# A change to a kernel

A Trainium2 kernel in raw Bass. Each change is traced through the code before it is run; then its result is given, and at the end why.

## The inputs

From the reference program:

~~~python
D_MODEL = 1024
BATCH = 1
SEQ = 256
DEPTH = 2
CTX_LEN = 256
GRID_W = 64
GLA_HEADS = 4
GLA_DK = 64
GLA_DV = 128
GLA_KW = GLA_HEADS * GLA_DK
GLA_VW = GLA_HEADS * GLA_DV
DECAY_RANK = 16
GATE_NORMALIZER = 16.0
CHUNK = 64
CONV_CH = D_MODEL - GLA_VW
CONV_K = 3
MIX_W = GLA_VW + CONV_CH
PROJ_SIZES = (GLA_KW, GLA_KW, GLA_VW, GLA_VW, DECAY_RANK, DECAY_RANK, CONV_CH, CONV_CH, CONV_CH)
PROJ_W = sum(PROJ_SIZES)
D_FF = 2816
N_EXPERTS = 8
TOP_K = 2
D_FF_EXPERT = 3584
N_DENSE = (DEPTH + 1) // 2
N_MOE = DEPTH // 2
EPS = 1e-6
kernel_name = "hybrid_gla_shortconv_moe_dit"
_drawn_inputs = setup_inputs
def setup_inputs(seed: int = 0) -> dict:
    key = jax.random.key(seed)
    ks = iter(jax.random.split(key, 32))
    nrm = lambda shape, scale: jax.random.normal(next(ks), shape, jnp.float32) * scale
    gain = lambda shape: 1.0 + nrm(shape, 0.02)
    d = D_MODEL
    return {
        "x": nrm((BATCH, SEQ, d), 1.0),
        "c": nrm((BATCH, d), 1.0),
        "ctx": nrm((BATCH, CTX_LEN, d), 1.0),
        "c_ctx": nrm((d,), 1.0),
        "w_mod": nrm((DEPTH, d, 6 * d), d ** -0.5),
        "b_mod": nrm((DEPTH, 6 * d), 0.02),
        "g_mix_pre": gain((DEPTH, d)),
        "g_mix_post": gain((DEPTH, d)),
        "w_in": nrm((DEPTH, d, PROJ_W), d ** -0.5),
        "w_decay": nrm((DEPTH, 2, DECAY_RANK, GLA_KW), DECAY_RANK ** -0.5),
        "b_decay": nrm((DEPTH, 2, GLA_KW), 0.5),
        "gla_norm": gain((DEPTH, GLA_DV)),
        "conv_w": nrm((DEPTH, CONV_K, CONV_CH), CONV_K ** -0.5),
        "w_out": nrm((DEPTH, MIX_W, d), MIX_W ** -0.5),
        "g_ffn_pre": gain((DEPTH, d)),
        "g_ffn_post": gain((DEPTH, d)),
        "w1": nrm((N_DENSE, d, D_FF), d ** -0.5),
        "w3": nrm((N_DENSE, d, D_FF), d ** -0.5),
        "w2": nrm((N_DENSE, D_FF, d), D_FF ** -0.5),
        "w_router": nrm((N_MOE, d, N_EXPERTS), d ** -0.5),
        "e_w1": nrm((N_MOE, N_EXPERTS, d, D_FF_EXPERT), d ** -0.5),
        "e_w3": nrm((N_MOE, N_EXPERTS, d, D_FF_EXPERT), d ** -0.5),
        "e_w2": nrm((N_MOE, N_EXPERTS, D_FF_EXPERT, d), D_FF_EXPERT ** -0.5),
    }
def setup_inputs(seed=0):
    import zlib
    import numpy as np
    out = dict(_drawn_inputs(seed))
    spreads = {}
    factors = {'gla_norm': 4.047}
    for name, (base, spread) in spreads.items():
        noise = np.random.default_rng([zlib.crc32(name.encode()), seed]).standard_normal(out[name].shape)
        drawn = base * np.exp(spread * noise) if base else spread * noise
        out[name] = __import__('jax').numpy.asarray(drawn.astype(out[name].dtype))
    for name, factor in factors.items():
        out[name] = (out[name] * factor).astype(out[name].dtype)
    return out
~~~

## The kernel

This version passes the check below. Parts that the changes do not touch are left out, as marked.

~~~python
from contextlib import ExitStack
import numpy as np
import concourse.bass as bass
from concourse import mybir
F32 = mybir.dt.float32
BF16 = mybir.dt.bfloat16
F32R = mybir.dt.float32r
I32 = mybir.dt.int32
U8 = mybir.dt.uint8
ALU = mybir.AluOpType
ACT = mybir.ActivationFunctionType
LOG_AND_EXP = "natural_log_exp_and_others"
AX_X = mybir.AxisListType.X
P = 128
D = 1024
KD = D // P
CTX, SEQ = 256, 256
TOK = CTX + SEQ
TT = SEQ // P
DEPTH = 2
HEADS, DK, DV = 4, 64, 128
# ... lines 22 to 25 left out
NG = TOK // P
GATE_NORM = 16.0
# ... lines 28 to 30 left out
NE = 8
# ... lines 32 to 35 left out
BM, GMP, GMO, GFP, GFO, BD, GN, CW, CC, CX = 0, 48, 56, 64, 72, 80, 84, 85, 97, 105
# ... lines 37 to 43 left out
BLK = 512
# ... lines 45 to 48 left out
FEW = 64
# ... lines 50 to 64 left out
def plan():
    uses = []
    turn = [0]
    def use(name, bank, *chunks):
        uses.append((name, bank, chunks))
    def rot():
        turn[0] += 1
        return (turn[0] - 1) % 4
# ... lines 73 to 89 left out
    for L in range(DEPTH):
# ... lines 91 to 142 left out
        use(("ssq", 2 * L + 1), 5)
        if L == 0:
            for j in range(JF):
                use(("ffg", j), rot(), ("ff", j // 2))
                use(("ffu", j), rot(), ("ff", j // 2))
            for half in range(2):
                for m in range(4):
                    use(("y2", 4 * half + m), 4 + m if half == 0 else rot(), *[("w2", half, i) for i in range(3)])
            use(("yss", 1), 4)
            mods("second", (5, 6, 7))
# ... lines 153 to 162 stand in the diff
    uses = plan()
    tile_at, bank_of, nth_of = {}, {}, {}
    chunk_order, chunk_last = [], {}
    count = [0] * 8
    for n, (name, bank, chunks) in enumerate(uses):
        tile_at[name], bank_of[name], nth_of[name] = n, bank, count[bank]
        count[bank] += 1
# ... lines 170 to 180 left out
    with ExitStack() as stack:
        def sb(name, shape, dt=F32):
            return stack.enter_context(nc.sbuf_tensor(name, shape, dt))
        def sem(name):
            return stack.enter_context(nc.semaphore(name))
# ... lines 186 to 190 left out
        xT = sb("xT", [P, KD, TOK])
# ... lines 192 to 197 left out
        norms, norms_r = sb_twice("norms", [P, 6, TOK])
        sq, rs, tmp = norms[:, 0:2, :], norms[:, 2:4, :], norms[:, 4:6, :]
        ident = sb("ident", [P, P])
        ones = sb("ones", [P, P])
        masks = sb("masks", [P, len(LEVELS), P], U8)
        first0 = sb("first0", [P, TOK], U8)
        last0 = sb("last0", [P, TOK], U8)
        vecs = sb("vecs", [P, DEPTH, VROWS])
        modv = sb("modv", [P, DEPTH, 6, KD, 2])
        csil = sb("csil", [P, KD, 32])
        rank_rows = sb("rank_rows", [2 * RANK, 2])
        dec = sb("dec", [P, 2, RT, NCH])
# ... lines 210 to 215 stand in the diff
        def part(at, *dims, of=work):
            n = int(np.prod(dims))
            a = of[:, at:at + n]
            if len(dims) == 2:
                a = a.rearrange("p (a b) -> p a b", a=dims[0])
            if len(dims) == 3:
                a = a.rearrange("p (a b c) -> p a b c", a=dims[0], b=dims[1])
            if len(dims) == 4:
                a = a.rearrange("p (a b c d) -> p a b c d", a=dims[0], b=dims[1], c=dims[2])
            return a
# ... lines 226 to 239 left out
        w2_high = part(0, 2, 512, of=work_r)
        ff_high = part(1024, 2, TOK, of=work_r)
        ff_low = part(2048, 2, TOK, of=work_r)
        htok = part(0, TT, D)
        xsel = part(2048, KD, P)
        xsel_high = part(0, KD, P, of=work_r)
        xsel_low = part(1024, KD, P, of=work_r)
        xsel2 = part(JF * TOK + 1024, KD, P)
        yslot = part(5120, 2, D)
        swt = part(7168, 2, SEQ)
        swt_up = part(7680, SEQ)
# ... lines 251 to 257 stand in the diff
        tie = part(13696, NE * NE)
        rank_words = part(13760, 2, TT, NE * NE)
        spare_words = mixT[:, :, :].rearrange("p a b -> p (a b)")
# ... lines 261 to 278 left out
        osb = hT[:, :, :].rearrange("p a b -> p (a b)").rearrange("p (t d) -> p t d", t=NG)
# ... lines 280 to 284 left out
        drained = [sem(f"bank{i}_drained") for i in range(8)]
        chunk_in = [sem(f"chunk_in{i}") for i in range(SLOTS)]
        rows_in = sem("rows_in")
        consts_in = [sem(f"consts_in{i}") for i in range(DEPTH)]
# ... lines 289 to 296 left out
        scaled = sem("scaled")
        mod_ready = sem("mod_ready")
        h_ready = sem("h_ready")
        res_ready = sem("res_ready")
# ... lines 301 to 313 left out
        vstep = sem("vector_step")
# ... lines 315 to 345 left out
        sum_ready = sem("sum_ready")
        sum_done = sem("sum_done")
        x_split = sem("x_split")
# ... lines 349 to 354 stand in the diff
        first_square, squares_used = {}, {}
        for name, tiles in sums:
            first_square[name] = len(sq_free)
            squares_used[name] = passed[0]
            for k in range(tiles - 1):
# ... lines 360 to 369 left out
        def wait_tile(eng, name):
            eng.wait_ge(tile_ready, tile_at[name] + 1)
        def wait_drained(eng, name):
            eng.wait_ge(drained[bank_of[name]], nth_of[name] + 1)
        def drains(ins, name):
            ins.then_inc(drained[bank_of[name]], 1)
        def bank(name):
            return ps[bank_of[name]]
# ... lines 378 to 414 left out
        def _(sp):
# ... lines 416 to 443 left out
            for e in range(NE):
                for b, i in ORDER:
# ... lines 446 to 456 left out
                    else:
                        r0 = b * BLK + (i - 4) * 2 * P
                        sp.dma_start(dst.rearrange("p (k n) -> p k n", k=2),
                                     rows(e_w2[0, e, r0:r0 + 2 * P], 0, D)).then_inc(piece_in[s], 16)
            for i in range(4):
                wait_drained(sp, ("out", i))
                sp.dma_start(out[0, (i // 2) * P:(i // 2 + 1) * P, (i % 2) * 512:(i % 2 + 1) * 512],
                             osb[:, i // 2, (i % 2) * 512:(i % 2 + 1) * 512]).then_inc(stored, 16)
            sp.wait_ge(stored, 64)
        @block.gpsimd
        def _(pool):
# ... lines 468 to 472 left out
            wait_drained(pool, ("y", DEPTH - 1, 0))
# ... lines 474 to 476 left out
            pool.memset(yacc, 0.0).then_inc(sums_clear, 1)
            wait_drained(pool, ("y", DEPTH - 1, KD - 1))
            pool.memset(hid, 0.0).then_inc(sums_clear, 1)
        @block.tensor
        def _(pe):
            at = [0]
            def begin(name, ahead=0):
                assert tile_at[name] == at[0] + ahead, name
                if nth_of[name]:
                    pe.wait_ge(drained[bank_of[name]], nth_of[name])
                return bank(name)
            def end(ins):
                ins.then_inc(tile_ready, 1)
                at[0] += 1
# ... lines 491 to 516 left out
            def square_sum(name, tiles, n):
                for k in range(tiles):
                    add_square(name, k, tiles, n)
# ... lines 520 to 571 left out
            for L in range(DEPTH):
# ... lines 573 to 703 left out
                if L == 0:
# ... lines 705 to 722 left out
                    for half in range(2):
# ... lines 724 to 728 left out
                        for i in range(3):
                            w = slot(("w2", half, i), ring_r).rearrange("p (k n) -> p k n", k=KD)
                            for k in range(8 * i, min(8 * i + 8, JF)):
                                d = half * JF + k
                                pe.wait_ge(w2_split, 2 * d + 2)
                                for m in range(4):
                                    cols = slice(m * P, (m + 1) * P)
# ... lines 736 to 749 left out
            for k in range(KD):
                pe.wait_ge(h_ready, 3 * KD + k + 1)
                for t in range(TT):
                    ins = pe.matmul(acc[:, t * NE:(t + 1) * NE], hT[:, k, CTX + t * P:CTX + (t + 1) * P], wr[:, k, :],
                                    start=(k == 0 and t == 0), stop=(k == KD - 1), skip_group_check=True)
            end(ins)
            for i in range(4):
                acc = begin(("ht", i))
                for j in range(4):
                    k = 4 * (i % 2) + j
# ... lines 760 to 765 stand in the diff
            acc = begin(("pos",))
            pe.matmul(acc[:, 0:NE], before, sel[:, 0, :], start=True, stop=True)
            pe.matmul(acc[:, NE:2 * NE], ones[:], sel[:, 0, :], start=True, stop=False)
            pe.matmul(acc[:, NE:2 * NE], before, sel[:, 1, :], start=False, stop=True)
            pe.matmul(acc[:, 2 * NE:3 * NE], ones[:], sel[:, 0, :], start=True, stop=False)
            end(pe.matmul(acc[:, 2 * NE:3 * NE], ones[:], sel[:, 1, :], start=False, stop=True))
# ... lines 772 to 774 left out
            def gather(e, half):
                acc = ps[4 + half]
                for j in range(4):
                    m = 4 * half + j
                    for t in range(TT):
                        ins = pe.matmul(acc[:, j * P:(j + 1) * P], htok[:, t, m * P:(m + 1) * P],
                                        selg[:, e % 2, t, 0:P], start=(t == 0), stop=(t == TT - 1))
                ins.then_inc(gather_ready, 1)
            def turn_weights(e):
                for t in range(TT):
                    ins = pe.transpose(ps[7][:, t * P:(t + 1) * P], selw[:, e % 2, t, 0:P], ident[:])
                ins.then_inc(swt_ready, 1)
            def next_gather(e, half):
                if e + 1 < NE:
# ... lines 789 to 804 stand in the diff
                pe.sem_inc(extra_ready, 3)
                pe.sem_inc(high_used, PER)
                def hidden(b, half):
                    acc = ps[2 + b % 2]
# ... lines 809 to 847 left out
                if e:
                    pe.wait_ge(sum_done, 4 * e)
# ... lines 850 to 858 left out
                down(NB - 2)
                down(NB - 1).then_inc(y_ready, STEPS)
                next_gather(e, 1)
                if e + 1 < NE:
# ... lines 863 to 870 stand in the diff
                    n = e * PER + PLACE[b, i]
                    w_high_ = highs[n % HIGHS]
                    w_low_ = piece_words(e, b, i, ring_r)
                    pe.wait_ge(high_ready, n + 1)
                    for q in range(4):
                        cols = slice(q * BLK, (q + 1) * BLK)
                        pe.matmul(outs[q], high[q], w_high_[:, cols], start=q < first, stop=False,
                                  skip_group_check=True)
                        ins = pe.matmul(outs[q], low[q], w_high_[:, cols], start=False, stop=False,
# ... lines 880 to 917 left out
                if e:
                    pe.wait_ge(sum_done, 4 * e)
# ... lines 920 to 929 left out
                down(NB - 1).then_inc(y_ready, STEPS)
                next_gather(e, 1)
                if e + 1 < NE:
# ... lines 933 to 939 stand in the diff
                pe.wait_ge(xsel_scalar, e + 1)
                if e:
                    pe.wait_ge(sum_done, 4 * e)
                for half in range(2):
                    acc = ps[4 + half]
                    for j in range(4):
                        m = 4 * half + j
                        for t in range(TT):
                            ins = pe.matmul(acc[:, j * P:(j + 1) * P], htok[:, t, m * P:(m + 1) * P],
                                            selg[:, e % 2, t, P:2 * P], start=(t == 0), stop=(t == TT - 1))
# ... lines 950 to 954 left out
                for b in range(NB):
# ... lines 956 to 977 left out
                    for s in range(2):
# ... lines 979 to 981 left out
                        for i in range(2):
                            wait_piece(pe, e, b, 4 + i)
                            for jj in range(2):
                                j = 2 * i + jj
                                for half in range(2):
                                    o = jj * D + half * BLK
                                    ins = pe.matmul(ps[half][:], eh[:, s, j * P:(j + 1) * P],
# ... lines 989 to 993 left out
                next_gather(e, 0)
                next_gather(e, 1)
                if e + 1 < NE:
# ... lines 997 to 1004 stand in the diff
            turn_weights(0)
# ... lines 1006 to 1018 stand in the diff
        @block.scalar
        def _(act):
            act.wait_ge(vrow_clear, 1)
# ... lines 1022 to 1041 left out
            def square(src, n):
                i = n_sq[0]
                if i >= 2:
                    act.wait_ge(*sq_free[i - 2])
                act.activation(sq[:, i % 2, 0:n], src, ACT.Square).then_inc(sq_ready, 1)
                n_sq[0] += 1
            def inverse_rms(name, n, width):
                wait_tile(act, name)
                i = n_rs[0]
                if i >= 2:
                    act.wait_ge(*rs_free[i - 2])
                r = rs[:, i % 2, 0:n]
                drains(act.activation(r, bank(name)[:, 0:n], ACT.Ln, scale=1.0 / width, bias=eps[:]), name)
                wait_drained(act, name)
                act.activation(r, r, ACT.Exp, scale=-0.5).then_inc(rs_ready, 1)
                n_rs[0] += 1
            def wait_mods(layer, s):
                act.wait_ge(mod_ready, 12 * layer + 2 * s + 2)
            def modulate(norm, layer, s, c0, split=False):
                wait_mods(layer, s + 1)
                scale, shift = modv[:, layer, s + 1], modv[:, layer, s]
                halves = [(1, slice(CTX, TOK))] if c0 else [(0, slice(0, CTX)), (1, slice(CTX, TOK))]
                for k in range(KD):
                    act.wait_ge(scaled, 2 * KD * norm + k + 1)
                    if split:
                        for w, cols in halves:
                            act.activation(x_high[:, k, cols], hT[:, k, cols], ACT.Identity,
                                           scale=scale[:, k, w:w + 1], bias=shift[:, k, w:w + 1])
                    for w, cols in halves:
                        ins = act.activation(hT[:, k, cols], hT[:, k, cols], ACT.Identity,
                                             scale=scale[:, k, w:w + 1], bias=shift[:, k, w:w + 1])
                    ins.then_inc(h_ready, 1)
            def gated(name, m, layer, s, c0):
                gate = modv[:, layer, s, m]
# ... lines 1076 to 1078 left out
                drains(act.activation(hT[:, m, CTX:], src[:, CTX - c0:TOK - c0], ACT.Identity, scale=gate[:, 1:2]), name)
            def take_vectors(L):
                wait_tile(act, ("vec", L))
                drains(act.copy(vecs[:, L, :], bank(("vec", L))[:, 0:VROWS]), ("vec", L))
# ... lines 1083 to 1092 left out
            def take_rows(*chunks):
                for layer, i in chunks:
# ... lines 1095 to 1097 left out
                    drains(act.copy(mrow, bank(("mrow", layer, i))[:]), ("mrow", layer, i))
# ... lines 1099 to 1101 left out
            for L in range(DEPTH):
# ... lines 1103 to 1105 left out
                if L:
                    for k in range(KD):
                        act.wait_ge(res_ready, (2 * L - 1) * KD + k + 1)
# ... lines 1109 to 1111 left out
                for m in range(RT):
                    wait_tile(act, ("q", L, m))
                    drains(act.mul(qT[:, m, c0:], bank(("q", L, m))[:, 0:n], DK ** -0.5), ("q", L, m))
                for m in range(RT):
                    wait_tile(act, ("k", L, m))
                    drains(act.copy(kT[:, m, :], bank(("k", L, m))[:]), ("k", L, m))
                for i in range(4):
                    wait_tile(act, ("z", L, i))
                    drains(act.activation(la[:, i // 2, i % 2, :], bank(("z", L, i))[:], ACT.Identity,
                                          bias=v[:, BD + i:BD + i + 1]), ("z", L, i))
# ... lines 1122 to 1128 left out
                act.activation(lvl[:, 0], lvl[:, 0], ACT.Ln, bias=one[:]).then_inc(lnz_ready, 1)
                for g in range(NG):
                    wait_tile(act, ("v", L, g))
                    drains(act.copy(vtok[:, g, :], bank(("v", L, g))[:]), ("v", L, g))
                for s in range(len(LEVELS)):
                    for side in range(2):
                        act.wait_ge(diff_ready, 4 * (len(LEVELS) * L + s) + 2 * side + 2)
                        buf = lvl[:, s % 2, side, :, c0:]
                        act.activation(buf, buf, ACT.Exp, scale=1.0 / GATE_NORM).then_inc(decay_ready, 1)
                    if L == 0 and s < 5:
                        take_rows((0, 4 + s))
                    if s < 2:
                        for m in (2 * s, 2 * s + 1):
                            wait_tile(act, ("g", L, m))
                            drains(act.copy(mixT[:, m, c0:], bank(("g", L, m))[:, 0:n]), ("g", L, m))
                    else:
# ... lines 1145 to 1147 left out
                        drains(act.copy(tmp[:, 0, 0:n], bank(("C", L, s - 2))[:, 0:n]), ("C", L, s - 2))
                if L == 0:
                    take_rows(*MODS["keys"])
                for d in range(2):
                    act.wait_ge(state_diff, 2 * L + d + 1)
                    act.activation(lvl[:, 0, d], lvl[:, 0, d], ACT.Exp, scale=1.0 / GATE_NORM).then_inc(state_exp, 1)
                wait_tile(act, ("P", L, len(LEVELS), 3))
                for d in range(2):
                    act.activation(lvl[:, 1, d, :, c0:], cum[:, d, :, c0:], ACT.Exp,
                                   scale=1.0 / GATE_NORM).then_inc(state_exp, 1)
                for d in range(2):
                    edge = CHUNK - 1 if d == 0 else 0
                    ends = cum[:, d].rearrange("p r (c t) -> p r c t", t=CHUNK)[:, :, :, edge]
                    act.activation(dec[:, d], ends, ACT.Exp, scale=1.0 / GATE_NORM).then_inc(state_exp, 1)
                for i in range(4):
                    wait_tile(act, ("kt", L, i))
                    g0 = 2 * (i % 2)
                    drains(act.copy(kdt[:, i // 2, g0:g0 + 2, :],
# ... lines 1166 to 1189 left out
                for k in range(KD):
                    act.wait_ge(res_ready, 2 * L * KD + k + 1)
# ... lines 1192 to 1194 left out
                if L == 0:
                    for j in range(JF):
# ... lines 1197 to 1199 left out
                        drains(act.activation(tmp[:, j % 2, :], bank(("ffg", j))[:], ACT.Silu), ("ffg", j))
                    act.preload_act_table_set(LOG_AND_EXP)
                    for m in range(KD):
                        wait_tile(act, ("y2", m))
                        square(bank(("y2", m))[:], n)
                        if m < 4:
                            gated(("y2", m), m, 0, 5, 0)
                    inverse_rms(("yss", 1), n, D)
                    for m in range(4, KD):
                        if m - 4 < len(MODS["second"]):
                            take_rows(MODS["second"][m - 4])
                        gated(("y2", m), m, 0, 5, 0)
# ... lines 1212 to 1217 stand in the diff
            def take_gather(e):
                act.wait_ge(gather_ready, 2 * e + 2)
                src = ps[5][:].rearrange("p (m t) -> p m t", m=4)
                act.copy(xsel_high[:, 4:8, :], src).then_inc(xsel_high_ready, 1)
                act.copy(xsel[:, 4:8, :], src).then_inc(xsel_scalar, 1)
            def few(e):
                H = FEW
                act.sem_inc(high_ready, PER)
                for b in range(NB):
# ... lines 1227 to 1229 left out
                    act.activation(esg[H:2 * H, b % 2, :], ps[2 + b % 2][0:H, :], ACT.Silu).then_inc(esg_ready, 2)
                    act.wait_ge(turn_ready, e * STEPS + 2 * b + 2)
                    act.copy(eh[:, b % 2, 0:256], ps[6 + b % 2][:, 0:256]).then_inc(eh_ready, 2)
                act.wait_ge(y_ready, STEPS * (e + 1))
                act.copy(yslot[0:H, 0, 0:512], ps[0][0:H, :]).then_inc(y_scalar, STEPS)
                if e + 1 < NE:
                    take_gather(e + 1)
            def mid(e):
                def split(n):
                    if n < PER:
# ... lines 1240 to 1245 left out
                        act.copy(highs[at_ % HIGHS], piece_words(e, b, i)).then_inc(high_ready, 1)
                def gate(b):
# ... lines 1248 to 1250 left out
                    act.activation(esg[:, b % 2, :], ps[2 + 2 * (b % 2)][:], ACT.Silu).then_inc(esg_ready, 2)
                def turned(b):
                    act.wait_ge(turn_ready, e * STEPS + 2 * b + 2)
                    act.copy(eh_high[:, b % 2, :], ps[6 + b % 2][:]).then_inc(eh_ready, 2)
# ... lines 1255 to 1263 left out
                act.copy(yslot[:, 0, 0:512], ps[0][:]).then_inc(y_scalar, STEPS)
                if e + 1 < NE:
                    take_gather(e + 1)
            def big(e):
                act.sem_inc(high_ready, PER)
                for b in range(NB):
                    for s in range(2):
# ... lines 1271 to 1273 left out
                        act.activation(esg[:, s, :], ps[2 + 2 * s][:], ACT.Silu).then_inc(esg_ready, 1)
                    for s in range(2):
                        act.wait_ge(turn_ready, e * STEPS + 2 * b + s + 1)
                        act.copy(eh[:, s, :], ps[6 + s][:]).then_inc(eh_ready, 1)
                act.sem_inc(y_scalar, STEPS)
                if e + 1 < NE:
                    take_gather(e + 1)
            take_gather(0)
# ... lines 1282 to 1292 stand in the diff
            n_rs = [0]
            def step(ins):
                steps[0] += 1
# ... lines 1296 to 1299 left out
            step(dve.memset(eps[:], EPS))
            step(dve.memset(one[:], 1.0))
            step(dve.memset(ones[:], 1.0))
# ... lines 1303 to 1317 left out
            dve.tensor_copy(itmp, ident[:]).then_inc(consts_done, 1)
            for k in range(KD):
                wait_tile(dve, ("xt", k))
                drains(dve.tensor_copy(xT[:, k, :], bank(("xt", k))[:]), ("xt", k))
# ... lines 1322 to 1350 left out
            def divide(dst, src, r):
                dve.tensor_tensor(dst, src, r, ALU.mult).then_inc(scaled, 1)
            def inverse(n):
                n_rs[0] += 1
                dve.wait_ge(rs_ready, n_rs[0])
                return rs[:, (n_rs[0] - 1) % 2, 0:n]
# ... lines 1357 to 1368 left out
            def add_branch(post, names, c0):
                r = inverse(TOK - c0)
                def scale(k):
                    wait_drained(dve, names(k))
                    divide(hT[:, k, c0:], hT[:, k, c0:], r)
                scale(0)
                for k in range(KD):
                    if k + 1 < KD:
# ... lines 1377 to 1391 stand in the diff
                    i = first_square[name] + k
                    dve.wait_ge(sq_ready, i + 1)
                    if k == 0:
                        ins = dve.tensor_copy(acc, sq[:, i % 2, 0:n])
                    else:
                        dve.wait_ge(sq_used, squares_used[name] + k)
                        ins = dve.tensor_tensor(acc, acc, sq[:, i % 2, 0:n], ALU.add)
# ... lines 1399 to 1401 left out
            def take_mods(*chunks):
                for layer, i in chunks:
# ... lines 1404 to 1409 left out
                    drains(dve.tensor_reduce(dst, part_, AX_X, ALU.add), name)
                    wait_drained(dve, name)
                    bias = vecs[:, layer, BM + 4 * i:BM + 4 * i + 4].unsqueeze(2).broadcast_to([P, 4, 2])
                    gain = {1: GMP, 2: GMO, 4: GFP, 5: GFO}.get(s)
                    ins = dve.tensor_tensor(dst, dst, bias, ALU.add)
                    if gain is None:
                        ins.then_inc(mod_ready, 1)
                    else:
# ... lines 1418 to 1420 left out
                        add = 1.0 if s in (1, 4) else 0.0
                        dve.scalar_tensor_tensor(out=dst, in0=dst, scalar=add, in1=g, op0=ALU.add,
                                                 op1=ALU.mult).then_inc(mod_ready, 1)
# ... lines 1424 to 1427 left out
            for L in range(DEPTH):
# ... lines 1429 to 1436 left out
                drains(dve.tensor_scalar(a2[:, 1, :], acc[0:2 * RANK, :], rank_rows[:, 1:2], None, ALU.mult), ("a", L))
# ... lines 1438 to 1459 left out
                        wait_tile(dve, ("P", L, s - 1, 3))
# ... lines 1461 to 1465 left out
                def take_scores(s):
                    for b in range(c0 // P, 4):
# ... lines 1468 to 1470 left out
                        if s == 0:
                            same = ident[:].unsqueeze(1).broadcast_to([P, 4, P])
                            drains(dve.scalar_tensor_tensor(out=att[:, b], in0=acc, scalar=2.0, in1=same,
                                                            op0=ALU.mult, op1=ALU.mult), name)
                        else:
                            wait_drained(dve, ("P", L, s - 1, b))
                            mask = masks[:, s - 1, :].unsqueeze(1).broadcast_to([P, 4, P])
                            drains(dve.copy_predicated(att[:, b], mask, acc), name)
                def conv(i):
# ... lines 1480 to 1483 left out
                    drains(dve.tensor_tensor(u, tmp[:, 0, 0:n], bank(dve_h)[:, 0:n], ALU.mult), dve_h)
                    wait_drained(dve, dve_h)
                    y = mixT[:, HEADS + i, c0:]
                    dve.tensor_scalar(y, u, v[:, CW + 4 + i:CW + 5 + i], None, ALU.mult).then_inc(conv_read, 1)
# ... lines 1488 to 1503 left out
                    drains(dve.tensor_tensor(y, y, bank(dve_b)[:, 0:n], ALU.mult), dve_b)
# ... lines 1505 to 1509 left out
                for s in range(len(LEVELS)):
# ... lines 1511 to 1514 left out
                    for side, t in ((0, qT), (1, kT)):
                        dve.wait_ge(decay_ready, 2 * (len(LEVELS) * L + s) + side + 1)
                        buf = lvl[:, s % 2, side, :, c0:]
                        dve.tensor_tensor(buf, buf, t[:, :, c0:], ALU.mult).then_inc(level_ready, 1)
# ... lines 1519 to 1523 left out
                wait_tile(dve, ("P", L, len(LEVELS) - 1, 3))
# ... lines 1525 to 1529 left out
                for d in range(2):
                    dve.wait_ge(state_exp, 6 * L + d + 1)
                    dve.tensor_tensor(lvl[:, 0, d], lvl[:, 0, d], kT, ALU.mult).then_inc(state_ops, 1)
                take_scores(len(LEVELS))
                for d in range(2):
                    dve.wait_ge(state_exp, 6 * L + d + 3)
                    dve.tensor_tensor(lvl[:, 1, d, :, c0:], lvl[:, 1, d, :, c0:], qT[:, :, c0:],
                                      ALU.mult).then_inc(state_ops, 1)
# ... lines 1538 to 1541 left out
                for d in range(2):
                    order = list(range(NCH)) if d == 0 else list(range(3, -1, -1)) + list(range(NCH - 1, 3, -1))
                    seen = set()
                    for at_, ch in enumerate(order):
# ... lines 1546 to 1553 left out
                        for r in range(RT):
                            add = acc[:, (2 * j + r) * DV:(2 * j + r + 1) * DV]
# ... lines 1556 to 1566 left out
                            if closes and r == RT - 1:
                                drains(ins, name)
# ... lines 1569 to 1572 left out
                dve.tensor_copy(small[:, 14, 1:2], ones[:, 0:1]).then_inc(states_ready, 1)
# ... lines 1574 to 1576 left out
                for h in range(HEADS):
# ... lines 1578 to 1582 left out
                    drains(dve.tensor_tensor(t, r, bank(name)[:, 0:n], ALU.mult), name)
                    wait_drained(dve, name)
                    dve.wait_ge(gate_ready, HEADS * L + h + 1)
                    dve.scalar_tensor_tensor(out=mixT[:, h, c0:], in0=t, scalar=v[:, GN:GN + 1], in1=mixT[:, h, c0:],
                                             op0=ALU.mult, op1=ALU.mult).then_inc(mix_ready, 1)
# ... lines 1588 to 1596 left out
                if L == 0:
                    for j in range(JF):
# ... lines 1599 to 1602 left out
                        wait_drained(dve, ("ffg", j))
                        drains(dve.tensor_tensor(ffh[:, j, :], tmp[:, j % 2, :], bank(("ffu", j))[:], ALU.mult),
                               ("ffu", j))
                    for d in range(2 * JF):
# ... lines 1607 to 1612 stand in the diff
            dve.tensor_scalar(tie, iota_e, 0.5, None, ALU.is_gt).then_inc(consts2_done, 1)
            dve.wait_ge(consts2_done, 3)
            wait_tile(dve, ("lg",))
            lg = small[:, 12:14, :]
            drains(dve.tensor_copy(lg, bank(("lg",))[:, 0:TT * NE].rearrange("p (t e) -> p t e", t=TT)), ("lg",))
            wait_drained(dve, ("lg",))
            top = small[:, 11, 0:TT]
            step(dve.tensor_reduce(top, lg, AX_X, ALU.max))
# ... lines 1621 to 1656 left out
            drains(dve.tensor_copy(cnt_i[:], acc[0:1, 2 * NE:3 * NE]), ("pos",))
# ... lines 1658 to 1662 left out
            dve.tensor_copy(small[:, 14, 2:3], ones[:, 0:1]).then_inc(route_ready, 1)
            def select(e):
                if e >= 2:
                    dve.wait_ge(sum_done, 4 * (e - 1))
                for t in range(TT):
# ... lines 1668 to 1670 left out
                    dve.tensor_scalar(selw[:, e % 2, t, :], slotno, one_hot, share[:, t, e:e + 1],
                                      ALU.is_equal, ALU.mult).then_inc(sel_ready, 1)
            def take_gather(e):
# ... lines 1674 to 1680 left out
                low_part(xsel_low[:, 4:8, :], ps[5][:].rearrange("p (m t) -> p m t", m=4),
                         xsel_high[:, 4:8, :].bitcast(F32)).then_inc(xsel_vector, 1)
            def take_weights(e):
                dve.wait_ge(swt_ready, e + 1)
                dve.tensor_copy(swt[:, e % 2, :], ps[7][:, 0:SEQ]).then_inc(swt_done, 1)
            def add_slots(e):
# ... lines 1687 to 1694 stand in the diff
                dve.sem_inc(low_ready, PER)
                dve.sem_inc(eh_low_ready, STEPS)
                dve.wait_ge(swt_done, e + 1)
                dve.tensor_copy(swt_up[H:2 * H, :], swt[0:H, e % 2, :])
                for b in range(NB):
# ... lines 1700 to 1702 left out
                    for q in range(2):
                        cols = slice(q * 256, (q + 1) * 256)
                        dve.tensor_tensor(hid[H * q:H * q + H, b % 2, 0:256], esg[H:2 * H, b % 2, cols],
                                          ps[2 + b % 2][H:2 * H, cols], ALU.mult).then_inc(hid_ready, 1)
# ... lines 1707 to 1711 left out
                dve.tensor_copy(yslot[H:2 * H, 0, 0:512], ps[0][H:2 * H, :]).then_inc(y_vector, STEPS)
# ... lines 1713 to 1715 left out
            def mid(e):
# ... lines 1717 to 1724 left out
                def gate(b):
# ... lines 1726 to 1728 left out
                    dve.tensor_tensor(hid[:, b % 2, :], esg[:, b % 2, :], ps[3 + 2 * (b % 2)][:],
                                      ALU.mult).then_inc(hid_ready, 2)
# ... lines 1731 to 1745 left out
                dve.tensor_copy(yslot[:, 0, 512:1024], ps[1][:]).then_inc(y_vector, STEPS)
# ... lines 1747 to 1750 left out
            def big(e):
                dve.sem_inc(low_ready, PER)
                dve.sem_inc(eh_low_ready, STEPS)
                for half in range(2):
                    dve.wait_ge(extra_ready, 3 * e + half + 1)
                    dve.tensor_copy(xsel2[:, 4 * half:4 * half + 4, :],
                                    ps[4 + half][:].rearrange("p (m t) -> p m t", m=4)).then_inc(extra_done, 1)
                dve.wait_ge(extra_ready, 3 * e + 3)
                dve.tensor_copy(swt2, ps[7][:, 0:SEQ]).then_inc(extra_done, 1)
                for b in range(NB):
                    for s in range(2):
# ... lines 1762 to 1764 left out
                        dve.tensor_tensor(hid[:, s, :], esg[:, s, :], ps[3 + 2 * s][:],
                                          ALU.mult).then_inc(hid_ready, 1)
# ... lines 1767 to 1784 left out
                add_slots(e)
            select(0)
            take_gather(0)
            take_weights(0)
# ... lines 1789 to 1799 stand in the diff
def kernel(**inputs):
    import concourse.bacc as bacc
    from concourse.bass_utils import run_bass_kernel_spmd
# ... lines 1803 to 1808 left out
    args.append(nc.dram_tensor("out_0", (1, SEQ, D), F32, kind="ExternalOutput").ap())
# ... lines 1810 to 1812 left out
~~~

## The check

Each version is built for the chip and then run in the instruction-level simulator with its race detector on. The run must end, and the outputs must be finite and agree with the reference within bounds. A version can fail by a data race, a semaphore race, a deadlock, NaN or inf, wrong values, a read of memory that it has not written, or a refusal by the build. The simulator fills memory that was never written with NaN and refuses most reads of bytes that still belong to an earlier tile.

## Change 1, to the kernel above

~~~diff
--- before.py
+++ after.py
@@ -153,10 +153,11 @@
     use(("lg",), 6)
     for i in range(4):
         use(("ht", i), rot())
+    for i in range(2):
+        use(("gate", i), 4 + i)
     use(("pos",), 7)
-    use(("yss", 3), 4)
     for i in range(4):
-        use(("out", i), rot())
+        use(("out", i), (0, 1, 4, 5)[i])
     return uses
 def hybrid_backbone(nc, x, c, ctx_in, c_ctx, w_mod, b_mod, g_mix_pre, g_mix_post, w_in, w_decay, b_decay, gla_norm,
                     conv_w, w_out, g_ffn_pre, g_ffn_post, w1, w3, w2, w_router, e_w1, e_w3, e_w2, out):
@@ -210,6 +211,7 @@
         wr = sb("wr", [P, KD, NE])
         small = sb("small", [P, 16, NE])
         cnt_i = sb("cnt_i", [1, NE], I32)
+        token_sums = sb("token_sums", [P, 6])
         eps = sb("eps", [P, 1])
         one = sb("one", [P, 1])
         ps = [stack.enter_context(nc.psum_tensor(f"ps{i}", [P, 512], F32)) for i in range(8)]
@@ -251,7 +253,8 @@
         swt2 = part(7936, SEQ)
         selg = part(8192, 2, TT, 256)
         selw = part(9216, 2, TT, 256)
-        yacc = part(3072, KD, SEQ)
+        yacc = part(3072, TT, D)
+        gate_diag, gate_rows = xT[:, :, 0:P], xT[:, :, P:2 * P]
         esg = part(10240, 2, BLK)
         slotno = part(13312, 256)
         before = part(13568, P)
@@ -349,6 +352,12 @@
         w_split = sem("w_split")
         w2_split = sem("w2_split")
         w2_used = sem("w2_used")
+        gate_diag_ready = sem("gate_diag_ready")
+        squares_in = sem("squares_in")
+        token_sum_ready = sem("token_sum_ready")
+        token_ln = sem("token_ln")
+        token_rs = sem("token_rs")
+        y_gated = sem("y_gated")
         stored = sem("stored")
         sq_free, rs_free = [], []
         passed = [0, 0]
@@ -760,6 +769,13 @@
                     o = CTX + (i // 2) * P
                     ins = pe.transpose(acc[:, j * P:(j + 1) * P], hT[:, k, o:o + P], ident[:])
                 end(ins)
+            pe.wait_ge(gate_diag_ready, 1)
+            for i in range(2):
+                acc = begin(("gate", i))
+                for j in range(4):
+                    ins = pe.matmul(acc[:, j * P:(j + 1) * P], ones[:], gate_diag[:, 4 * i + j, :], start=True,
+                                    stop=True)
+                end(ins)
             pe.wait_ge(sel_counted, 1)
             pe.wait_ge(consts2_done, 3)
             sel = small[:, 0:2, :]
@@ -789,16 +805,14 @@
                     pe.wait_ge(sel_ready, 4 * (e + 2))
                     gather(e + 1, half)
             def add_slots(e, y, w, tiles):
-                for i in range(4):
-                    acc = ps[(2, 3, 6, 7)[i]]
-                    if i == 3 and e + 1 < NE:
+                for t in range(TT):
+                    if t == 1 and e + 1 < NE:
                         pe.wait_ge(swt_done, e + 2)
-                    for mi in range(2):
-                        m = 2 * i + mi
+                    for half in range(2):
                         for s in range(tiles):
-                            ins = pe.matmul(acc[:, mi * SEQ:(mi + 1) * SEQ], y(s, m), w(s, m),
-                                            start=(s == 0), stop=(s == tiles - 1))
-                    ins.then_inc(sum_ready, 1)
+                            ins = pe.matmul(ps[(2, 3, 6, 7)[2 * t + half]][:], w(s, half)[:, t * P:(t + 1) * P],
+                                            y(s, half), start=(s == 0), stop=(s == tiles - 1))
+                        ins.then_inc(sum_ready, 1)
             def few(e):
                 H = FEW
                 x = xsel
@@ -863,8 +877,8 @@
                     turn_weights(e + 1)
                 pe.wait_ge(y_vector, STEPS * (e + 1))
                 pe.wait_ge(y_scalar, STEPS * (e + 1))
-                add_slots(e, lambda s, m: yslot[H * (m // 4):H * (m // 4) + H, 0, (m % 4) * P:(m % 4 + 1) * P],
-                          lambda s, m: swt_up[H:2 * H, :] if m // 4 else swt[0:H, e % 2, :], 1)
+                add_slots(e, lambda s, half: yslot[H * half:H * half + H, 0, 0:512],
+                          lambda s, half: swt_up[H:2 * H, :] if half else swt[0:H, e % 2, :], 1)
             def mid(e):
                 pe.sem_inc(extra_ready, 3)
                 def piece_product(b, i, outs, high, low, first, last):
@@ -933,7 +947,8 @@
                     turn_weights(e + 1)
                 pe.wait_ge(y_vector, STEPS * (e + 1))
                 pe.wait_ge(y_scalar, STEPS * (e + 1))
-                add_slots(e, lambda s, m: yslot[:, 0, m * P:(m + 1) * P], lambda s, m: swt[:, e % 2, :], 1)
+                add_slots(e, lambda s, half: yslot[:, 0, half * 512:(half + 1) * 512],
+                          lambda s, half: swt[:, e % 2, :], 1)
             def big(e):
                 pe.sem_inc(high_used, PER)
                 pe.wait_ge(xsel_vector, e + 1)
@@ -997,8 +1012,8 @@
                     turn_weights(e + 1)
                 pe.wait_ge(y_vector, STEPS * (e + 1))
                 pe.wait_ge(y_scalar, STEPS * (e + 1))
-                add_slots(e, lambda s, m: yslot[:, s, m * P:(m + 1) * P],
-                          lambda s, m: swt2[:, :] if s else swt[:, e % 2, :], 2)
+                add_slots(e, lambda s, half: yslot[:, s, half * 512:(half + 1) * 512],
+                          lambda s, half: swt2[:, :] if s else swt[:, e % 2, :], 2)
             pe.wait_ge(sel_ready, 4)
             gather(0, 0)
             gather(0, 1)
@@ -1006,13 +1021,10 @@
             for e in range(NE):
                 chosen = pe.value_load(cnt_i[0:1, e:e + 1], min_val=0, max_val=SEQ)
                 by_width(pe, chosen, lambda: few(e), lambda: mid(e), lambda: big(e))
-            pe.wait_ge(sum_done, 4 * NE)
-            square_sum(("yss", 3), KD, SEQ)
             for i in range(4):
                 acc = begin(("out", i))
                 for j in range(4):
                     k = 4 * (i % 2) + j
-                    pe.wait_ge(res_ready, 3 * KD + k + 1)
                     o = CTX + (i // 2) * P
                     ins = pe.transpose(acc[:, j * P:(j + 1) * P], xT[:, k, o:o + P], ident[:])
                 end(ins)
@@ -1212,6 +1224,10 @@
             for i in range(4):
                 wait_tile(act, ("ht", i))
                 drains(act.copy(htok[:, i // 2, (i % 2) * 512:(i % 2 + 1) * 512], bank(("ht", i))[:]), ("ht", i))
+            for i in range(2):
+                wait_tile(act, ("gate", i))
+                drains(act.copy(gate_rows[:, 4 * i:4 * i + 4, :],
+                                bank(("gate", i))[:].rearrange("p (k n) -> p k n", k=4)), ("gate", i))
             act.wait_ge(logits_in, 2)
             act.activation(small[:, 4:6, :], small[:, 2:4, :], ACT.Exp).then_inc(ex_ready, 1)
             act.wait_ge(route_ready, 1)
@@ -1282,11 +1298,16 @@
             for e in range(NE):
                 chosen = act.value_load(cnt_i[0:1, e:e + 1], min_val=0, max_val=SEQ)
                 by_width(act, chosen, lambda: few(e), lambda: mid(e), lambda: big(e))
-            act.wait_ge(sum_done, 4 * NE)
             act.preload_act_table_set(LOG_AND_EXP)
-            for k in range(KD):
-                square(yacc[:, k, :], SEQ)
-            inverse_rms(("yss", 3), SEQ, D)
+            for i in range(4):
+                act.wait_ge(sum_done, 4 * (NE - 1) + i + 1)
+                act.activation(tmp[:, i % 2, 0:512], yacc[:, i // 2, (i % 2) * 512:(i % 2 + 1) * 512], ACT.Square,
+                               accum_out=token_sums[:, i:i + 1]).then_inc(squares_in, 1)
+            act.wait_ge(token_sum_ready, 1)
+            act.activation(token_sums[:, 4:6], token_sums[:, 4:6], ACT.Ln, scale=1.0 / D,
+                           bias=eps[:]).then_inc(token_ln, 1)
+            act.wait_ge(token_ln, 1)
+            act.activation(token_sums[:, 4:6], token_sums[:, 4:6], ACT.Exp, scale=-0.5).then_inc(token_rs, 1)
         @block.vector
         def _(dve):
             steps = [0]
@@ -1377,15 +1398,6 @@
                         scale(k + 1)
                     dve.wait_ge(scaled, KD * (2 * post + 1) + k + 1)
                     dve.tensor_tensor(xT[:, k, c0:], xT[:, k, c0:], hT[:, k, c0:], ALU.add).then_inc(res_ready, 1)
-            def add_experts(gate):
-                r = inverse(SEQ)
-                for k in range(KD):
-                    if k >= 2:
-                        dve.wait_ge(res_ready, 3 * KD + k - 1)
-                    divide(tmp[:, k % 2, 0:SEQ], yacc[:, k, :], r)
-                    dve.wait_ge(scaled, 7 * KD + k + 1)
-                    dve.scalar_tensor_tensor(out=xT[:, k, CTX:], in0=tmp[:, k % 2, 0:SEQ], scalar=gate[:, k, 1:2],
-                                             in1=xT[:, k, CTX:], op0=ALU.mult, op1=ALU.add).then_inc(res_ready, 1)
             def add_squares(name, n, between):
                 acc = tmp[:, 0, 0:n]
                 for k in range(KD - 1):
@@ -1607,6 +1619,9 @@
                         split_step(d)
                     add_branch(1, lambda k: ("y2", k), 0)
                     take_mods(*MODS["second"])
+            for k in range(KD):
+                ins = dve.tensor_scalar(gate_diag[:, k, :], ident[:], modv[:, 1, 5, k, 1:2], None, ALU.mult)
+            ins.then_inc(gate_diag_ready, 1)
             dve.wait_ge(iota2_done, 3)
             dve.tensor_copy(slotno, iota_s).then_inc(consts2_done, 1)
             dve.tensor_scalar(before, iota_b, 0.5, None, ALU.is_gt).then_inc(consts2_done, 1)
@@ -1687,8 +1702,8 @@
                 for i in range(4):
                     acc = ps[(2, 3, 6, 7)[i]]
                     dve.wait_ge(sum_ready, 4 * e + i + 1)
-                    dve.tensor_tensor(yacc[:, 2 * i:2 * i + 2, :], yacc[:, 2 * i:2 * i + 2, :],
-                                      acc[:].rearrange("p (m t) -> p m t", m=2), ALU.add).then_inc(sum_done, 1)
+                    y = yacc[:, i // 2, (i % 2) * 512:(i % 2 + 1) * 512]
+                    dve.tensor_tensor(y, y, acc[:], ALU.add).then_inc(sum_done, 1)
             def few(e):
                 H = FEW
                 dve.sem_inc(extra_done, 3)
@@ -1789,11 +1804,20 @@
             for e in range(NE):
                 chosen = dve.value_load(cnt_i[0:1, e:e + 1], min_val=0, max_val=SEQ)
                 by_width(dve, chosen, lambda: few(e), lambda: mid(e), lambda: big(e))
-            add_experts(modv[:, 1, 5])
             for i in range(4):
+                y = yacc[:, i // 2, (i % 2) * 512:(i % 2 + 1) * 512].rearrange("p (k n) -> p k n", k=4)
+                dve.wait_ge(squares_in, i + 1)
+                dve.tensor_tensor(y, y, gate_rows[:, 4 * (i % 2):4 * (i % 2) + 4, :], ALU.mult).then_inc(y_gated, 1)
+            sums_ = token_sums[:, 0:4].rearrange("p (t h) -> p t h", t=TT)
+            dve.tensor_reduce(token_sums[:, 4:6], sums_, AX_X, ALU.add).then_inc(token_sum_ready, 1)
+            dve.wait_ge(token_rs, 1)
+            for i in range(4):
+                cols = slice((i % 2) * 512, (i % 2 + 1) * 512)
                 wait_tile(dve, ("out", i))
-                drains(dve.tensor_copy(osb[:, i // 2, (i % 2) * 512:(i % 2 + 1) * 512], bank(("out", i))[:]),
-                       ("out", i))
+                dve.wait_ge(y_gated, i + 1)
+                drains(dve.scalar_tensor_tensor(out=osb[:, i // 2, cols], in0=yacc[:, i // 2, cols],
+                                                scalar=token_sums[:, 4 + i // 2:5 + i // 2], in1=bank(("out", i))[:],
+                                                op0=ALU.mult, op1=ALU.add), ("out", i))
 _INS = ["x", "c", "ctx", "c_ctx", "w_mod", "b_mod", "g_mix_pre", "g_mix_post", "w_in", "w_decay", "b_decay",
         "gla_norm", "conv_w", "w_out", "g_ffn_pre", "g_ffn_post", "w1", "w3", "w2", "w_router",
         "e_w1", "e_w3", "e_w2"]
~~~

### Trace

1. Hunks in order.
- Plan: `("gate", i)` on banks 4 and 5 before `("pos",)`; `("yss", 3)` gone; `out` moves to banks 0, 1, 4, 5.
- Buffers: `token_sums` [128, 6]; `yacc` becomes [128, TT, D]; `gate_diag` and `gate_rows` are columns 0:128 and 128:256 of `xT`.
- Six new semaphores.
- PE: gate matmuls, turned `add_slots`, its three call sites, removal of `wait_ge(sum_done, 4 * NE)`, `square_sum` and the `res_ready` wait.
- ACT: drains of `gate`; squares with `accum_out`; Ln and Exp on `token_sums`.
- DVE: `add_experts` removed, `gate_diag` written, new `add_slots` slices, new tail.

2. Plan order. PE `begin` asserts `tile_at[name] == at[0] + ahead`. PE emits lg, ht 0–3, gate 0–1, pos, out 0–3, and the plan lists them so. The gate and out names carry no chunks. Whether lines 355–369 take `sums` from `uses` or by hand is left out.

3. `xT` columns 0:256. Does anything still read context columns when DVE writes `gate_diag`? That write follows the loop over L. In layer 1 the residual is `xT[:, k, c0:]`, and the final transposes use `o = CTX + ...`, so columns 256 and up. The earlier readers of the context columns fed the layer 1 mixing norm, whose results DVE has long since waited for. No later context reader is printed.

4. `gate_diag` values. `modv[:, 1, 5, k, 1:2]` is a [128, 1] fp32 scalar, index 1 as in the removed `gate[:, k, 1:2]`. It is DVE's own write; is the read stale? The Trainium skill's VectorE page warns that DVE order alone does not cover a read after write. The `mod_ready` increments belong to `take_mods`, and the printed last call stands in layer 0; since then DVE has waited on layer 1 results of PE and ACT that depend on later DVE instructions. Any take in layer 1 itself is left out.

5. Gate tiles. Only k = 7 increments `gate_diag_ready`; DVE is a strict FIFO, so 1 means all eight. `ones.T @ diag` gives [128, 128] with row value gate[n] on every partition. Four matmuls with `start=True` share a bank, at columns 0, 128, 256, 384. The Trainium skill's PSUM page says `first_mm` clears bits, not data; each group is one matmul, so nothing accumulates and the columns stay. ACT copies [128, 4, 128] into `gate_rows[:, 4i:4i+4, :]`.

6. Can this deadlock? PE at gate waits for DVE; DVE writes `gate_diag` before `wait_tile(dve, ("lg",))`, so it needs nothing from PE after lg. ACT drains ht and gate before `logits_in`; PE has issued both before `sel_counted`. No cycle.

7. Bank 4 again: `gather(0, 0)` writes `ps[4]` outside the plan. Is ACT's gate drain done? ACT issues the gate copies before the Exp that gives `ex_ready`, and PE's `sel_ready` 4 follows DVE routing, whose use of the exponentials is in lines left out. ACT itself then waits `route_ready`, and the Exp result likely feeds routing. In-order ACT puts the gate copies first.

8. `add_slots`. t = 0: half 0 to `ps[2]`, half 1 to `ps[3]`; t = 1: `ps[6]`, `ps[7]`. Stationary `w(s, half)[:, t*128:...]` is [slots, 128 tokens], moving `y(s, half)` is [slots, 512 channels], output [128, 512], one bank of fp32. DVE adds `ps[(2,3,6,7)[i]]` to `yacc[:, i//2, (i%2)*512:...]`, i = 2t + half. For few, half 1 uses partitions 64–127 of both `yslot` and `swt_up`, the same start for both operands. For big, s = 0 starts and s = 1 stops within each bank before the next bank opens.

9. `swt_done` wait moved earlier, before i = 2. DVE `add_slots` is one unbroken loop i = 0..3, fully printed, and the old wait stood before i = 3. DVE's copy of `ps[7]` must therefore already precede the whole loop, or the old version would have hung. The earlier wait is met as well, and it still guards `ps[7]`.

10. `yacc` region: 2·1024 words at 3072, equal to the former 8·256, so Pool's memset covers it. Accumulation over experts: DVE for e + 1 waits `sum_ready`, and PE first waits `sum_done` ≥ 4(e + 1), so its own earlier add has landed.

11. Early out transposes, with the `sum_done` wait gone. `ps[0]`, `ps[1]`: PE has passed `y_vector` and `y_scalar` 8·STEPS, raised by their readers in few and mid; for big the DVE reader is in lines left out. `ps[4]`, `ps[5]`: mid and big readers feed `hid_ready`, which must precede the transposes of `hid`; the last gather's readers feed `xsel`, and both engines' later y increments follow. `out` does not touch 2, 3, 6, 7, where DVE still adds. The removed `res_ready` wait concerned the expert residual, which `xT` no longer receives; the mixing residual is behind `h_ready` 3·KD + 8.

12. ACT tail. `sum_done` 29, 30, 31, 32 correspond to i = 0..3 of the last expert. Square writes `tmp[:, i % 2, 0:512]`, exactly TOK wide. i = 2 rewrites `tmp[:, 0]` with no wait; both writers are ACT, a strict FIFO, and nobody reads that scratch, so no value depends on it. A skill page for write-after-write on ACT is lacking. Columns 0–3 of `token_sums` get one accumulator each.

13. DVE tail. `squares_in` ≥ i + 1 precedes the in-place gating of piece i, so squares see ungated values. After i = 3 the reduce of [128, 2, 2] reads four finished columns and writes 4:6, columns (t = 0, t = 1). ACT waits `token_sum_ready`, does Ln, waits `token_ln`, does Exp; DVE waits `token_rs`. No stale same-engine read remains. `gate_rows` was written by ACT before `ex_ready`.

14. Final instruction: `in0` SBUF, `in1` PSUM, scalar [128, 1] SBUF; one PSUM tensor input, as allowed. `y_gated` i + 1 covers DVE's own gated write. Result: x + y·gate·rs, the old formula in token layout. `osb` is written after PE has finished its hT readers, and SP waits `("out", i)` drained.

15. Weighing. Nothing found fails. The riskiest new access is `gate_rows`/`gate_diag` inside `xT`, closed by `xT[:, k, c0:]` in layer 1 and `o = CTX + ...`; second is the early `ps[0]` transpose, closed by `pe.wait_ge(y_scalar, STEPS * (e + 1))` and its twin on `y_vector`. Residual doubt lies in left-out lines and the ACT rewrite of `tmp`. The forecast is a pass.

Verdict before the run: it passes the check (chance of passing: 85 in 100).

### Result

The version failed with a data race.

~~~text
RaceCondition: Single-core race (core 0)
READ(modv) without proper synchronization with prior op WRITE(modv) which is DVE instruction #741, but this READ is only synchronized with DVE instructions through #740.
Prior Instruction I-22435 : DVE TensorScalarPtr wait:S[vector_step]>=250 out=[dt.float32@modv_set+184:[[192, 128], [1, 8]]] in=[dt.float32@modv_set+184:[[192, 128], [1, 8]], 0, dt.float32@vecs_set+189:[[226, 128], [1, 4], [0, 2]]] op0=AluOpType.add reverse0=False op1=AluOpType.mult reverse1=False apply_transpose=False is_tensor_scalar_addr=False is_scalar_tensor_tensor=True is_tensor_tensor_scan=False negate_second_output=False  update:S[mod_ready]++1
Current Instruction I-22449 : DVE TensorScalarPtr out=[dt.float32@xT_set+2048:[[4096, 128], [1, 128]]] in=[dt.float32@ident_set:[[128, 128], [1, 128]], dt.float32@modv_set+185:[[192, 128], [1, 1]]] op0=AluOpType.mult reverse0=False op1=AluOpType.bypass reverse1=False apply_transpose=False is_tensor_scalar_addr=False is_scalar_tensor_tensor=False is_tensor_tensor_scan=False negate_second_output=False 
~~~

## Trying a fix

The message names two DVE instructions. The write, #741, puts eight values at `modv_set+184`. A layer of `modv` holds 6·8·2 = 96 words, so `modv[:, 1, 5]` starts at 176, and 184 is its k = 4 to 7: chunk 11 of layer 1 in `take_mods`. The read at +185 is `modv[:, 1, 5, 4, 1:2]` in the added `gate_diag` loop, and its output offset 2048 = 4·512 agrees. DVE has synchronised only through #740, and queue order is not completion. The close instruction names make a late take in a left-out layer 1 line likely. A repair must wait on the write's own `mod_ready` increment: the 24th, by `12 * layer + 2 * s + 2`. One wait before the loop covers all eight reads. ACT's rewrite of `tmp[:, i % 2]` leans on queue order too.

~~~diff
--- before.py
+++ after.py
@@ -1302,4 +1302,6 @@
             for i in range(4):
                 act.wait_ge(sum_done, 4 * (NE - 1) + i + 1)
+                if i >= 2:
+                    act.wait_ge(squares_in, i - 1)
                 act.activation(tmp[:, i % 2, 0:512], yacc[:, i // 2, (i % 2) * 512:(i % 2 + 1) * 512], ACT.Square,
                                accum_out=token_sums[:, i:i + 1]).then_inc(squares_in, 1)
@@ -1620,4 +1622,5 @@
                     add_branch(1, lambda k: ("y2", k), 0)
                     take_mods(*MODS["second"])
+            dve.wait_ge(mod_ready, 12 * DEPTH)
             for k in range(KD):
                 ins = dve.tensor_scalar(gate_diag[:, k, :], ident[:], modv[:, 1, 5, k, 1:2], None, ALU.mult)
~~~

Twelve chunks in each of two layers make 24 increments, all issued by DVE before this wait if each chunk is taken once, so it finishes and covers #741. ACT's new waits ask for squares 1 and 2 before their scratch is rewritten; those increments come from earlier ACT instructions, so no cycle arises. The risk is a different total of `mod_ready`, which would hang, or a second race in the reused `xT` columns or the tail that the first one hid. Chance of passing: 82 in 100.

The patched version passed the check.

The run confirms that the race on `modv` is gone, that `mod_ready` reaches 24 without a hang, and that no second fault shows; the patched version was not run on a chip. The first wait cures the fault and only delays the reads for k = 0 to 3 behind a later chunk. The `squares_in` waits were not run apart, so the need for them is unproven. The try said that a repair must wait on the write's own increment; that is too strict, because a wait on an increment that is ordered after the write would cover it too. The late layer 1 take was a guess at left-out lines.

## Why change 1 failed

The rule that decides the case comes from the message: order on DVE's queue does not order a read after a write, so the read needs an explicit drain before it or a wait that can be met only once the write has completed, on the write's own increment or on one that is ordered after it. Before the change, `add_experts` read the gate only after `inverse(SEQ)`, which waits for ACT's `rs_ready`, and after all the experts.

On a chip the outcome is not settled. The Trainium skill's VectorE page measured stale scalars back to back, gone after one intervening operation; here at least the reads for k = 0 to 3 intervene, but that measurement is no guarantee.

The trace in hindsight. Step 4 went wrong. It asked the right question and cited the right warning, then assumed that the write belonged to the printed layer 0 call and that later traffic had covered it. It conceded that a layer 1 take might exist and still closed. The printed code gave a firmer test: the write of a gained chunk in `take_mods` carries `.then_inc(mod_ready, 1)`, ACT's `wait_mods` gives the count that a reader needs, and the new DVE loop has no wait on `mod_ready` at all. Step 15 repeated the fault: it called the reused columns of `xT` the riskiest new access and did not name the read of `modv` among its doubts.

Step 12 is right that no value depends on the scratch, but its ground for the order is weak. It let `tmp[:, i % 2, 0:512]` be rewritten at i = 2 and i = 3 because ACT is a FIFO, but queue order does not show that the earlier write has landed when the next instruction starts. The patched version waits on `squares_in` there. Whether the checker would have refused the rewrite without that wait was not run.

To carry over. When a change adds a Vector read of a value that the Vector engine itself wrote, find an explicit drain between the two, or a wait before the read that can be met only after the write has completed: on the semaphore which that write increments, or on a later increment that is ordered after it. Queue order does not close it.
